# A change to a kernel

A Trainium2 kernel in Tile for eight cores. Each change is traced through the code before it is run; then its result is given, and at the end why.

## The inputs

From the reference program:

~~~python
D_MODEL = 1024
BATCH = 1
SEQ = 512
DEPTH = 1
PLE_DIM = 256
GRID_W = 64
ATTN_HEAD_DIM = 64
ATTN_HEADS = (D_MODEL // 2) // ATTN_HEAD_DIM
ATTN_KV_HEADS = ATTN_HEADS // 4
RET_HEAD_DIM = 128
RET_HEADS = (D_MODEL // 2) // RET_HEAD_DIM
ATTN_Q_W = ATTN_HEADS * ATTN_HEAD_DIM
ATTN_KV_W = ATTN_KV_HEADS * ATTN_HEAD_DIM
RET_W = RET_HEADS * RET_HEAD_DIM
IN_SPLITS = (ATTN_Q_W, ATTN_KV_W, ATTN_KV_W, RET_W, RET_W, RET_W, RET_W, D_MODEL, D_MODEL)
IN_W = ATTN_Q_W + 2 * ATTN_KV_W + 4 * RET_W + 2 * D_MODEL
D_FF = 4 * D_MODEL
Q_BLOCK = 128
RET_CHUNK = 128
ROPE_THETA = 10000.0
NORM_EPS = 1e-6
GN_EPS = 1e-5
kernel_name = "hybrid_gqa_retention_gated_encoder"
_drawn_inputs = setup_float32
def setup_float32(seed: int = 0) -> dict:
    key = jax.random.key(0)
    ks = jax.random.split(key, 20)
    f32 = jnp.float32
    def w(k, shape, fan_in):
        return jax.random.normal(k, shape, f32) * (fan_in ** -0.5)
    def gain(k, shape):
        return 1.0 + 0.05 * jax.random.normal(k, shape, f32)
    gamma0 = 1.0 - 2.0 ** (-5.0 - jnp.arange(RET_HEADS, dtype=f32))
    logit0 = jnp.log(gamma0) - jnp.log1p(-gamma0)
    decay_logit = logit0[None, None, :] + 0.05 * jax.random.normal(ks[5], (DEPTH, 2, RET_HEADS), f32)
    return {
        "x": jax.random.normal(ks[0], (BATCH, SEQ, D_MODEL), f32),
        "p": jax.random.normal(ks[1], (DEPTH, BATCH, SEQ, PLE_DIM), f32),
        "mix_norm": gain(ks[2], (DEPTH, D_MODEL)),
        "w_in": w(ks[3], (DEPTH, D_MODEL, IN_W), D_MODEL),
        "attn_q_norm": gain(ks[4], (DEPTH, ATTN_HEAD_DIM)),
        "attn_k_norm": gain(ks[6], (DEPTH, ATTN_HEAD_DIM)),
        "ret_decay_logit": decay_logit,
        "ret_norm_gain": gain(ks[7], (DEPTH, RET_W)),
        "w_attn_o": w(ks[8], (DEPTH, ATTN_Q_W, D_MODEL), ATTN_Q_W),
        "w_ret_o": w(ks[9], (DEPTH, RET_W, D_MODEL), RET_W),
        "w_out": w(ks[10], (DEPTH, D_MODEL, D_MODEL), D_MODEL),
        "mlp_norm": gain(ks[11], (DEPTH, D_MODEL)),
        "w_up": w(ks[12], (DEPTH, D_MODEL, D_FF), D_MODEL),
        "w_down": w(ks[13], (DEPTH, D_FF, D_MODEL), D_FF),
        "ple_norm": gain(ks[14], (DEPTH, D_MODEL)),
        "w_ple_gate": w(ks[15], (DEPTH, D_MODEL, D_MODEL), D_MODEL),
        "w_ple": w(ks[16], (DEPTH, PLE_DIM, D_MODEL), PLE_DIM),
        "final_norm": gain(ks[17], (D_MODEL,)),
    }
def setup_float32(seed=0):
    import zlib
    import numpy as np
    out = dict(_drawn_inputs(seed))
    spreads = {}
    factors = {'attn_q_norm': 8.0, 'attn_k_norm': 8.0, 'ret_norm_gain': 3.557, 'ple_norm': 27.29}
    for name, (base, spread) in spreads.items():
        noise = np.random.default_rng([zlib.crc32(name.encode()), seed]).standard_normal(out[name].shape)
        drawn = base * np.exp(spread * noise) if base else spread * noise
        out[name] = __import__('jax').numpy.asarray(drawn.astype(out[name].dtype))
    for name, factor in factors.items():
        out[name] = (out[name] * factor).astype(out[name].dtype)
    return out
def setup_inputs():
    return {k: jnp.asarray(v).astype(jnp.bfloat16) for k, v in setup_float32(0).items()}
~~~

## The kernel

This version passes the check below. Parts that the changes do not touch are left out, as marked.

~~~python
import ml_dtypes
import numpy as np
import concourse.bass as bass
from concourse import mybir
from concourse.kernels.custom_comms.operand import DstId, remote_transfer
from concourse.libnrt import PhysicalAddress, get_dma_mask_from_physical, logical_to_physical_core_id
G8 = [list(range(8))]
BF = mybir.dt.bfloat16
F32 = mybir.dt.float32
AF = mybir.ActivationFunctionType
ALU = mybir.AluOpType
AX = mybir.AxisListType
CORES = ("core_a", "core_b", "hbm")
def input_shard_spec():
    return {
        "p": (None, None, CORES, None),
        "w_up": (None, None, CORES),
        "w_down": (None, CORES, None),
    }
def _rope(head_dim):
    n = head_dim // 4
    freqs = (10000.0 ** (-np.arange(n, dtype=np.float32) / n)).astype(np.float32)
    row = np.repeat(np.arange(8, dtype=np.float32), 64)
    col = np.tile(np.arange(64, dtype=np.float32), 8)
    ang = np.concatenate([row[:, None] * freqs, col[:, None] * freqs], -1)
    return np.cos(ang).astype(np.float32), np.sin(ang).astype(np.float32)
def _tables():
# ... lines 28 to 42 left out
                    if it == 0:
                        sel[hf, g % 128, g // 128, p] = 1.0
    bf = ml_dtypes.bfloat16
    return (np.ascontiguousarray(ta.reshape(128, 256)), tq.reshape(256, 256).astype(bf), sel.reshape(256, 256).astype(bf), off.reshape(256, 1))
def kernel(tc, ins, outs):
    nc = tc.nc
    out = outs[0]
    ta_d, tq_d, sel_d, off_d = [nc.inline_tensor(t, name=n) for t, n in zip(_tables(), ("tab_a", "tab_q", "tab_sel", "tab_off"))]
    w_in = ins["w_in"]
    with tc.sbuf_pool(name="sb", bufs=1) as sb, tc.psum_pool(name="psp", bufs=8) as pp, \
            tc.manual_schedule(engines={mybir.EngineType.PE, mybir.EngineType.Activation, mybir.EngineType.DVE, mybir.EngineType.SP, mybir.EngineType.Pool}):
        SHARE = {"rl": "xn", "dn": "hT", "uT": "hTq", "mA": "qa", "mB": "qb", "zg0": "qn", "zg1": "dist",
                 "sm": "CT", "x1p": "ST", "yf": "junk1", "x2": "RB", "sq3": "junk0"}
        def T(shape, dt, name):
            return sb.tile(shape, dt, name=name, tag=SHARE.get(name, name))
        def PS(shape, dt, name):
            return pp.tile(shape, dt, name=name, tag="ps")
        g_rxs = [T([128, 8, 64], BF, f"g_rx{g}") for g in range(2)]
        kv_rx = T([128, 2, 512], BF, "kv_rx")
        oT_rx = T([128, 4, 64], BF, "oT_rx")
        ry_rx = T([128, 8, 32], BF, "ry_rx")
        z_rx = T([128, 4, 8, 2, 64], BF, "z_rx")
        PIECES = [(0, 2), (2, 2), (4, 2), (6, 1), (7, 1)]
        m_rx = [T([128, 8, n, 64], BF, f"m_rx{i}") for i, (_, n) in enumerate(PIECES)]
        out_rx = z_rx[:].rearrange("p a b c d -> p (a b c d)").rearrange("p (r d) -> p r d", r=8)
        shared = [t[:] for t in (kv_rx, *g_rxs, oT_rx, ry_rx, z_rx, *m_rx)]
        ones = T([128, 128], BF, "ones")
        nc.vector.memset(ones[:], 1.0)
        wz = T([128, 512], BF, "wz")
        nc.vector.memset(wz[:], 0.0)
        eps = T([128, 2], F32, "eps")
        nc.vector.memset(eps[:], 1e-6)
        ident = T([128, 128], BF, "ident")
        nc.gpsimd.affine_select(out=ident[:], in_=ones[:], compare_op=ALU.is_equal, fill=0.0, base=0,
                                pattern=[[-1, 128]], channel_multiplier=1)
        xn = T([128, 4, 1024], BF, "xn")
        gn8 = T([8, 128], BF, "gn8")
        gn16 = T([16, 128], BF, "gn16")
        nc.sync.dma_start(out=gn8[0:8, :], in_=ins["mix_norm"][0, :].rearrange("(k p) -> k p", p=128))
        for t in range(4):
            (nc.sync if t == 1 else nc.scalar).dma_start(out=xn[:, t, :], in_=ins["x"][0, t * 128:(t + 1) * 128, :])
        nc.scalar.preload_act_table_set("natural_log_exp_and_others")
        ta = T([128, 4, 2, 32], F32, "ta")
        aqk = T([128, 2, 64], BF, "aqk")
        pid = nc.sync.partition_id()
        vpid = nc.vector.partition_id()
        h = pid // 2
        hf = pid % 2
        kvh = pid // 4
        def wload(dst, col, n):
            nc.sync.dma_start(out=dst, in_=w_in[0, :, bass.ds(col, n)].rearrange("(k p) n -> p k n", p=128))
        wA = T([128, 8, 192], BF, "wA")
        wload(wA[:, :, 0:64], pid * 64, 64)
        wload(wA[:, :, 64:128], kvh * 64 + 512, 64)
        wload(wA[:, :, 128:192], kvh * 64 + 640, 64)
        nc.sync.dma_start(out=ta[:], in_=ta_d[:, :].rearrange("p (a b c) -> p a b c", a=4, b=2))
        nc.sync.dma_start(out=aqk[:, 0, :], in_=ins["attn_q_norm"][0, :].partition_broadcast(128))
        nc.sync.dma_start(out=aqk[:, 1, :], in_=ins["attn_k_norm"][0, :].partition_broadcast(128))
        dl = T([128, 2], BF, "dl")
        nc.sync.dma_start(out=dl[:], in_=ins["ret_decay_logit"][0, :, bass.ds(h, 1)].rearrange("a b -> (a b)").partition_broadcast(128))
        off = T([128, 1], F32, "off")
        nc.sync.dma_start(out=off[:], in_=off_d[bass.ds(hf * 128, 128), :])
        sel = T([128, 2, 128], BF, "sel")
        nc.sync.dma_start(out=sel[:], in_=sel_d[bass.ds(hf * 128, 128), :].rearrange("p (a b) -> p a b", a=2))
        wR = T([128, 8, 256], BF, "wR")
        wload(wR[:, :, 0:128], h * 128 + 1280, 128)
# ... lines 109 to 111 left out
        tqb = T([128, 2, 2, 64], BF, "tqb")
        nc.sync.dma_start(out=tqb[:], in_=tq_d[bass.ds(hf * 128, 128), :].rearrange("p (a b c) -> p a b c", a=2, b=2))
        wQ = T([128, 8, 256], BF, "wQ")
        wload(wQ[:, :, 0:128], h * 128 + 768, 128)
        wload(wQ[:, :, 128:256], h * 128 + 2304, 128)
        rgn = T([128, 128], BF, "rgn")
        nc.sync.dma_start(out=rgn[:], in_=ins["ret_norm_gain"][0, bass.ds(h * 128, 128)].partition_broadcast(128))
        xo = T([64, 1024], BF, "xo")
        nc.sync.dma_start(out=xo[:], in_=ins["x"][0, bass.ds(pid * 64, 64), :])
        wao = T([128, 4, 1024], BF, "wao")
        for j in range(4):
            nc.sync.dma_start(out=wao[:, j, :], in_=ins["w_attn_o"][0, :, :].rearrange("(r j p) n -> j r p n", r=8, j=4)[j])
        wro = T([128, 4, 1024], BF, "wro")
        wout = T([128, 8, 1024], BF, "wout")
        wup = T([128, 8, 512], BF, "wup")
        wdn = T([128, 4, 1024], BF, "wdn")
        wpg = T([128, 8, 1024], BF, "wpg")
        wpl = T([128, 2, 1024], BF, "wpl")
        pn = T([64, 256], BF, "pn")
        fgb = T([128, 512], BF, "fgb")
        def kload(dst, src, i, n, gate=None):
            if gate is not None:
                nc.vector.tensor_copy(out=dst[0:1, i, 0:1], in_=gate)
            nc.sync.dma_start(out=dst[:, i:i + n, :], in_=src[0, i * 128:(i + n) * 128, :].rearrange("(k p) n -> p k n", p=128))
        def load_wout(i, gate=None):
            g, hh = i // 2, i % 2
            dst = wout[:].rearrange("p (b k g) n -> p b g k n", b=2, g=2)[:, hh, g]
            if gate is not None:
                nc.vector.tensor_copy(out=dst[0:1, 0, 0:1], in_=gate)
            nc.sync.dma_start(out=dst, in_=ins["w_out"][0].rearrange("(b k g p) n -> b g p k n", b=2, g=2, p=128)[hh, g])
        for i, n in enumerate(("mlp_norm", "ple_norm")):
            nc.gpsimd.dma_start(out=gn16[i * 8:8 + i * 8, :], in_=ins[n][0, :].rearrange("(k p) -> k p", p=128))
        ident2 = T([128, 128], BF, "ident2")
        nc.gpsimd.tensor_scalar(out=ident2[:], in0=ident[:], scalar1=2.0, scalar2=None, op0=ALU.mult)
        pair = T([128, 128], F32, "pair")
        for a in range(2):
            nc.gpsimd.tensor_copy(out=pair[:, a * 64:a * 64 + 64], in_=ident[:, 0:64])
            nc.gpsimd.tensor_tensor(out=pair[:, a * 64:a * 64 + 64], in0=pair[:, a * 64:a * 64 + 64], in1=ident[:, 64:128], op=ALU.add)
        mhalf = T([128, 64], F32, "mhalf")
        nc.gpsimd.memset(mhalf[:], -0.5)
        def rsqrt_pool(dst, src, n, p=128):
            nc.gpsimd.tensor_tensor(out=dst, in0=src, in1=mhalf[0:p, 0:n], op=ALU.pow)
        def rsqrt_act(dst, src, scale):
            nc.scalar.activation(out=dst, in_=src, func=AF.Ln, scale=scale, bias=eps[:, 0:1])
            nc.scalar.activation(out=dst, in_=dst, func=AF.Exp, scale=-0.5)
        dist = T([128, 1024], F32, "dist")
        for a in range(2):
            nc.gpsimd.iota(dist[:, a * 512:a * 512 + 512].rearrange("p (b c d) -> p b c d", b=2, c=8), pattern=[[-256, 2], [64, 8], [1, 32]], base=-32 * a,
                           channel_multiplier=-1, allow_small_or_imprecise_dtypes=True)
        vv = T([128, 4, 65], BF, "vv")
        nc.gpsimd.memset(vv[:, :, 64:65], 1.0)
        qkT = T([65, 2, 512], BF, "qkT")
        nc.gpsimd.memset(qkT[64:65, 1, :], 1.0)
        def warm(n):
            pw = PS([128, 512], F32, "warm_ps")
            for i in range(n):
                nc.tensor.matmul(pw[:], ones[:], wz[:], start=True, stop=True)
        warm(7)
        with tc.collective(replica_groups=G8, shared_outs=shared, sems=5 + 4 + len(PIECES) + 4) as cc:
            sems = list(cc.sems)
            def send(dst, src, **kw):
                s = sems.pop(0)
                inc = cc.remote_dma_broadcast_einops(dst, src, remote_sem=s, **kw)
                cc.wait_inc(s, inc, acquire=[dst])
            def share2(dst, src):
                sem = sems.pop(0)
                for arm in tc.SwitchCoreId([mybir.EngineType.Pool], n=512):
                    rank = arm.logical % 8
                    transfers = []
                    for i, r in enumerate((rank, rank ^ 1)):
                        to = logical_to_physical_core_id(arm.logical - rank + r, arm.node_id_4, trn_type="TRN2")
                        pa = PhysicalAddress.from_phys(to)
                        mask = get_dma_mask_from_physical(arm.pa.phys, to)
                        mask = sum(1 << e for e in [e for e in range(16) if mask >> e & 1][i * 8:i * 8 + 8])
                        transfers.append(remote_transfer(dst_ids=[DstId(rid=pa.rid, pnc=pa.pnc)], dma_engine_mask=mask, remote_sem=sem.sem,
                                                         src=src, dst=dst[:, rank % 2]))
                    cc.remote_dma_fused(transfers)
                cc.wait_inc(sem, 16, acquire=[dst])
            QUARTER = [(slice(c * 64, c * 64 + 64), slice(e * 256, e * 256 + 256)) for e in range(2) for c in range(2)]
            def gather0(dst, src):
                four = [sems.pop(0) for _ in range(4)]
                for arm in tc.SwitchCoreId([mybir.EngineType.Pool], n=512):
                    rank = arm.logical % 8
# ... lines 195 to 197 left out
                    mask = sum(1 << e for e in [e for e in range(16) if mask >> e & 1][:8])
                    for i, sem in enumerate(four):
                        c2, ch = QUARTER[i]
                        cc.remote_dma(dst[c2, rank, ch], src[c2, ch], remote_sem=sem, pid=pa.pnc, routing_id=pa.rid, dma_engine_mask=mask)
                    if rank == 0:
                        for i, sem in enumerate(four):
                            c2, ch = QUARTER[i]
                            cc.wait_inc(sem, 64, acquire=[dst[c2, :, ch]])
            gf = T([128, 24], F32, "gf")
            gps = PS([128, 8], BF, "gps")
# ... lines 208 to 213 left out
            def sq_act(t):
                nc.scalar.activation(out=junk[0][:], in_=xn[:, t, :], func=AF.Square, accum_out=ss1[:, t:t + 1])
            def sq_dve(t):
                nc.vector.scalar_tensor_tensor(out=junk[1][:], in0=xn[:, t, :], scalar=1.0, in1=xn[:, t, :], op0=ALU.mult,
                                               op1=ALU.mult, accum_out=ss1[:, t:t + 1])
            def xT(kt):
                ps = PS([128, 512], BF, "xT_ps")
                for t in range(4):
                    nc.tensor.transpose(ps[:, t * 128:(t + 1) * 128], xn[:, t, kt * 128:(kt + 1) * 128], ident[:])
                if kt % 3 == 0:
                    nc.scalar.activation(out=hT[:, kt, :], in_=ps[:], func=AF.Copy, scale=gf[:, kt:kt + 1])
                else:
                    nc.vector.tensor_scalar(out=hT[:, kt, :], in0=ps[:], scalar1=gf[:, kt:kt + 1], scalar2=None, op0=ALU.mult)
            warm(4)
            sq_act(0)
            sq_dve(1)
# ... lines 230 to 233 left out
            rsqrt_act(rstd1[:], ss1[:], 1.0 / 1024)
            warm(2)
            CT = T([128, 4, 2, 64], F32, "CT")
            ST = T([128, 4, 2, 64], F32, "ST")
            def tabA():
                for i in range(2):
                    g1 = aqk[:, i, 0:32].unsqueeze(1).broadcast_to([128, 4, 32])
                    g2 = aqk[:, i, 32:64].unsqueeze(1).broadcast_to([128, 4, 32])
                    nc.vector.tensor_tensor(out=CT[:, :, i, 0:32], in0=ta[:, :, 0, :], in1=g1, op=ALU.mult)
                    nc.gpsimd.tensor_tensor(out=CT[:, :, i, 32:64], in0=ta[:, :, 0, :], in1=g2, op=ALU.mult)
                    nc.vector.scalar_tensor_tensor(out=ST[:, :, i, 0:32], in0=ta[:, :, 1, :], scalar=-1.0, in1=g2, op0=ALU.mult, op1=ALU.mult)
                    nc.gpsimd.tensor_tensor(out=ST[:, :, i, 32:64], in0=ta[:, :, 1, :], in1=g1, op=ALU.mult)
            sqj = T([128, 4, 2, 64], F32, "sqj")
            ssq = T([128, 4, 2], F32, "ssq")
# ... lines 248 to 253 left out
            def projA(t):
                ps = psA[t]
                for kt in range(8):
                    nc.tensor.matmul(ps[:], hT[:, kt, t * 128:(t + 1) * 128], wA[:, kt, :], start=(kt == 0), stop=(kt == 7))
            def statA(t):
                nc.scalar.activation(out=sqj[:, t], in_=psA[t][:, 0:128].rearrange("p (a d) -> p a d", a=2), func=AF.Square, scale=rstd1[:, t:t + 1])
            def sumA(hh):
                s2 = slice(hh * 2, hh * 2 + 2)
                nc.vector.tensor_reduce(out=ssq[:, s2], in_=sqj[:, s2], axis=AX.X, op=ALU.add)
            def normA(hh):
                s2 = slice(hh * 2, hh * 2 + 2)
                rsqrt_act(rqk[:, s2], ssq[:, s2], 1.0 / 64)
                nc.vector.tensor_tensor(out=rqk[:, s2], in0=rqk[:, s2], in1=rstd1[:, s2].unsqueeze(2).broadcast_to([128, 2, 2]), op=ALU.mult)
                for t in (hh * 2, hh * 2 + 1):
                    nc.vector.tensor_tensor(out=qn[:, t], in0=psA[t][:, 0:128].rearrange("p (a d) -> p a d", a=2),
                                            in1=rqk[:, t].unsqueeze(2).broadcast_to([128, 2, 64]), op=ALU.mult)
            def evacV(t):
                nc.scalar.activation(out=vv[:, t, 0:64], in_=psA[t][:, 128:192], func=AF.Copy, scale=rstd1[:, t:t + 1])
            def ropeA(hh):
                s2 = slice(hh * 2, hh * 2 + 2)
                nc.vector.tensor_tensor(out=qa[:, s2], in0=qn[:, s2], in1=CT[:, s2], op=ALU.mult)
                nc.vector.tensor_tensor(out=qb[:, s2, :, 0:32], in0=qn[:, s2, :, 32:64], in1=ST[:, s2, :, 0:32], op=ALU.mult)
                nc.vector.tensor_tensor(out=qb[:, s2, :, 32:64], in0=qn[:, s2, :, 0:32], in1=ST[:, s2, :, 32:64], op=ALU.mult)
                nc.vector.tensor_tensor(out=qr[:, s2], in0=qa[:, s2], in1=qb[:, s2], op=ALU.add)
            def transA(hh):
                pt = PS([64, 2, 256], BF, "qkT_ps")
                for t2 in range(2):
                    t = hh * 2 + t2
                    for a in range(2):
                        nc.tensor.transpose(pt[:, a, t2 * 128:(t2 + 1) * 128], qr[:, t, a, :], ident[:])
                nc.vector.tensor_copy(out=qkT[0:64, :, hh * 256:(hh + 1) * 256], in_=pt[:])
# ... lines 285 to 289 left out
            def rope128(dst, a, b, src, tab, n):
                half = lambda ap, i: ap[:, :, i * 64:(i + 1) * 64]
                c2 = tab[:, :, 0, :].unsqueeze(2).broadcast_to([128, n, 2, 64])
                nc.vector.tensor_tensor(out=a.rearrange("p t (a d) -> p t a d", a=2), in0=src.rearrange("p t (a d) -> p t a d", a=2), in1=c2, op=ALU.mult)
# ... lines 294 to 298 left out
            def projK(it):
                ps = psK[it] = PS([128, 256], F32, "K_ps")
                for kt in range(8):
                    nc.tensor.matmul(ps[:], hTq[:, kt, it * 4:(it + 1) * 4, :].rearrange("p s r -> p (s r)"), wR[:, kt, :], start=(kt == 0), stop=(kt == 7))
            def evacK(it):
                ps = psK[it]
                r = rstdq[:, it:it + 1]
                nc.scalar.activation(out=rkf[:, it, :], in_=ps[:, 0:128], func=AF.Copy, scale=r)
                nc.scalar.activation(out=kx[:, 256 + it * 128:384 + it * 128], in_=ps[:, 128:256], func=AF.Copy, scale=r)
            def transK():
                pk = PS([128, 256], BF, "rkT_ps")
                for it in range(2):
                    nc.tensor.transpose(pk[:, it * 128:(it + 1) * 128], kr[:, it, :], ident[:])
                nc.scalar.copy(out=kx[:, 0:256], in_=pk[:])
                share2(kv_rx[:], kx[:])
            negm = T([128, 4], BF, "negm")
            PT = T([128, 4, 512], BF, "PT")
            def scoreS(t):
                ps = PS([128, 512], F32, "S_ps")
                nc.tensor.matmul(ps[:], qkT[0:64, 0, t * 128:(t + 1) * 128], qkT[0:64, 1, :], start=True, stop=True)
                nc.vector.tensor_reduce(out=negm[:, t:t + 1], in_=ps[:], axis=AX.X, op=ALU.max, negate=True)
            def rowmax(hh):
                psm = PS([1, 256], F32, "m_ps")
                for t2 in range(2):
                    t = hh * 2 + t2
                    nc.tensor.matmul(psm[:, t2 * 128:(t2 + 1) * 128], negm[:, t:t + 1], ident[:], start=True, stop=True)
                nc.scalar.copy(out=qkT[64:65, 0, hh * 256:hh * 256 + 256], in_=psm[:])
# ... lines 326 to 347 left out
            def transO():
                pst = PS([64, 512], BF, "oT_ps")
                for t in range(4):
                    nc.tensor.transpose(pst[:, t * 128:(t + 1) * 128], on[:, t, :], ident[:])
                nc.scalar.copy(out=oT[:], in_=pst[:])
                send(oT_rx[:], oT[:], rearrange="R (j p) (S f) -> S (R p) j f", sizes={"j": 4, "p": 16})
# ... lines 354 to 358 left out
            def decay_a():
                nc.scalar.activation(out=da[:], in_=dl[:], func=AF.Abs)
                nc.scalar.activation(out=da[:], in_=da[:], func=AF.Exp, scale=-1.0)
                nc.scalar.activation(out=da[:], in_=da[:], func=AF.Ln, bias=1.0)
            def decay():
                nc.vector.scalar_tensor_tensor(out=lg[:], in0=dl[:], scalar=0.0, in1=da[:], op0=ALU.min, op1=ALU.subtract)
                nc.vector.tensor_scalar(out=cst[:, 0:1], in0=off[:], scalar1=-1.0, scalar2=None, op0=ALU.mult)
                nc.vector.scalar_tensor_tensor(out=cst[:, 1:2], in0=lg[:, 0:1], scalar=-1.0, in1=lg[:, 1:2], op0=ALU.mult, op1=ALU.subtract)
                nc.vector.tensor_tensor(out=cst[:, 2:3], in0=cst[:, 0:1], in1=lg[:, 1:2], op=ALU.mult)
                nc.gpsimd.tensor_scalar(out=dw[:], in0=dist[:], scalar1=cst[:, 0:1], scalar2=cst[:, 1:2], op0=ALU.min, op1=ALU.mult)
                nc.gpsimd.tensor_scalar(out=dist[:], in0=dist[:], scalar1=lg[:, 0:1], scalar2=None, op0=ALU.mult)
            rgnh = T([128, 128], F32, "rgnh")
            def decay2():
                nc.gpsimd.tensor_tensor(out=dw[:], in0=dist[:], in1=dw[:], op=ALU.add)
            def decay_exp():
                nc.scalar.activation(out=Dm[:].rearrange("p a b -> p (a b)"), in_=dw[:], func=AF.Exp, bias=cst[:, 2:3])
            hTq = T([128, 8, 8, 32], BF, "hTq")
            vhf = vpid % 2
            def copyQ(i):
                nc.vector.tensor_copy(out=hTq[:, i * 4:(i + 1) * 4], in_=hT[:, i * 4:(i + 1) * 4, :].rearrange("p k (s r) -> p k s r", s=8)[:, :, :, bass.ds(vhf * 32, 32)])
# ... lines 379 to 382 left out
            def splitR():
                nc.vector.tensor_copy(out=rhl[:, :, 0], in_=rstd1[:])
                nc.vector.tensor_tensor(out=rhl[:, :, 1], in0=rstd1[:], in1=rhl[:, :, 0], op=ALU.subtract)
            def statQ():
                psr = PS([128, 2, 2], F32, "rq_ps")
                for it in range(2):
                    for tt in range(2):
                        nc.tensor.matmul(psr[:, it, :], sel[:, tt, :], rhl[:, it * 2 + tt, :], start=(tt == 0), stop=(tt == 1))
                nc.vector.tensor_reduce(out=rstdq[:], in_=psr[:], axis=AX.X, op=ALU.add)
            psQ = {}
            def projQ(it):
                ps = psQ[it] = PS([128, 256], F32, "Q_ps")
                for kt in range(8):
                    nc.tensor.matmul(ps[:], hTq[:, kt, it * 4:(it + 1) * 4, :].rearrange("p s r -> p (s r)"), wQ[:, kt, :], start=(kt == 0), stop=(kt == 7))
            def evacQ(it):
                ps = psQ[it]
                nc.scalar.activation(out=rqf[:, it, :], in_=ps[:, 0:128], func=AF.Copy, scale=rstdq[:, it:it + 1])
                nc.scalar.activation(out=rgf[:, it, :], in_=ps[:, 128:256], func=AF.Copy, scale=rstdq[:, it:it + 1])
# ... lines 401 to 404 left out
            def transQ():
                pq = PS([128, 256], BF, "rqT_ps")
                for it in range(2):
                    nc.tensor.transpose(pq[:, it * 128:(it + 1) * 128], qr2[:, it, :], ident[:])
                nc.vector.tensor_copy(out=rqT[:], in_=pq[:])
            RS = T([128, 4, 256], BF, "RS")
            def scoreR(j2):
                ps = PS([128, 2, 256], F32, "R_ps")
                for j in range(2):
                    jt = j2 * 2 + j
                    nc.tensor.matmul(ps[:, j, :], kv_rx[:, j2, j * 128:(j + 1) * 128], rqT[:], start=True, stop=True)
                nc.vector.tensor_tensor(out=RS[:, j2 * 2:j2 * 2 + 2, :], in0=ps[:], in1=Dm[:, j2 * 2:j2 * 2 + 2, :], op=ALU.mult)
# ... lines 417 to 425 left out
            def silu_a():
                nc.gpsimd.tensor_scalar(out=rgnh[:], in0=rgn[:], scalar1=0.5, scalar2=None, op0=ALU.mult)
                nc.gpsimd.tensor_tensor(out=rgh[:], in0=rgf[:], in1=rgnh[:].unsqueeze(1).broadcast_to([128, 2, 128]), op=ALU.mult)
            def silu_b():
                nc.scalar.activation(out=thg[:], in_=rgf[:], func=AF.Tanh, scale=0.5)
                nc.vector.scalar_tensor_tensor(out=gsl[:], in0=thg[:], scalar=1.0, in1=rgh[:], op0=ALU.add, op1=ALU.mult)
            psY = []
            def retY():
                psy = PS([128, 2, 128], F32, "y_ps")
                psY.append(psy)
                for it in range(2):
                    for jt in range(4):
                        nc.tensor.matmul(psy[:, it, :], RS[:, jt, it * 128:(it + 1) * 128], kv_rx[:, jt // 2, 256 + jt % 2 * 128:384 + jt % 2 * 128], start=(jt == 0), stop=(jt == 3))
# ... lines 439 to 447 left out
            def retN():
                psy = psY[0]
                for it in range(2):
                    nc.vector.scalar_tensor_tensor(out=ryn[:, it, :], in0=psy[:, it, :], scalar=mv[:, it, 0:1], in1=gsl[:, it, :],
                                                   op0=ALU.subtract, op1=ALU.mult)
            def retD():
                for it in range(2):
                    nc.vector.tensor_scalar(out=dgy[:, it, :], in0=ident[:], scalar1=grs[:, it:it + 1], scalar2=None, op0=ALU.mult)
            def transY():
                psyt = PS([128, 256], F32, "yT_ps")
                for it in range(2):
                    nc.tensor.matmul(psyt[:, it * 128:(it + 1) * 128], ryn[:, it, :], dgy[:, it, :], start=True, stop=True)
                nc.vector.tensor_copy(out=ryT[:], in_=psyt[:])
                send(ry_rx[:], ryT[:], rearrange="R p (S f) -> S p R f")
            dg = T([128, 4, 128], BF, "dg")
            RB = T([128, 512], F32, "RB")
            tg = T([128, 2, 512], BF, "tg")
            ev = lambda ap, g: ap.rearrange("p (a b) f -> p a b f", b=2)[:, :, g, :]
            def rowBg():
                for t in range(4):
                    nc.vector.tensor_scalar(out=dg[:, t, :], in0=ident[:], scalar1=rstd1[:, t:t + 1], scalar2=None, op0=ALU.mult)
            def rowB():
                RBp = PS([128, 512], F32, "RB_ps")
                for t in range(4):
                    nc.tensor.matmul(RBp[:, t * 128:(t + 1) * 128], ones[:], dg[:, t, :], start=True, stop=True)
                nc.scalar.copy(out=RB[:], in_=RBp[:])
            psG = [None, None]
            def sendG(g):
                send(g_rxs[g][:], tg[:, g, :], rearrange="R p (S f) -> S p R f")
            def projG(g, half):
                if half == 0:
                    psG[g] = PS([128, 512], F32, "G_ps")
                ps = psG[g]
                for kt in range(half * 4, half * 4 + 4):
                    nc.tensor.matmul(ps[:], wG[:, kt, g * 128:(g + 1) * 128], hT[:, kt, :], start=(kt == 0), stop=(kt == 7))
            zgs = [T([128, 512], F32, f"zg{g}") for g in range(2)]
            def gateZ(g):
                nc.vector.tensor_tensor(out=zgs[g][:], in0=psG[g][:], in1=RB[:], op=ALU.mult)
            def gateT(g):
                nc.scalar.activation(out=tg[:, g, :], in_=zgs[g][:], func=AF.Tanh, scale=0.5)
                sendG(g)
            def gps2():
                gp = PS([128, 16], BF, "gps2")
                nc.tensor.transpose(gp[:], gn16[:], ident[0:16, 0:16])
                nc.vector.tensor_copy(out=gf[:, 8:24], in_=gp[:])
            copyQ(0)
            copyQ(1)
# ... lines 495 to 527 left out
            rope128(kr[:], ka[:], kb[:], rkf[:], tqb[:], 2)
            kload(wro, ins["w_ret_o"], 0, 2, kr[0:1, 1, 0:1])
            projQ(0)
            scoreS(0)
# ... lines 532 to 534 left out
            transK()
            kload(wro, ins["w_ret_o"], 2, 2, kx[0:1, 0:1])
            for i in range(3):
                load_wout(i)
            kload(wup, ins["w_up"], 0, 4)
            scoreS(3)
            evacQ(0)
# ... lines 542 to 565 left out
            retD()
            transY()
            transO()
            gateZ(1)
            gateT(1)
            pxo = PS([128, 8, 64], BF, "xoT_ps")
            for kt in range(8):
                nc.tensor.transpose(pxo[:, kt, :], xo[:, kt * 128:(kt + 1) * 128], ident[0:64, 0:64])
            warm(3)
            xoT = T([128, 8, 64], BF, "xoT")
            nc.scalar.copy(out=xoT[:], in_=pxo[:])
            mg = T([128, 8, 64], BF, "mg")
            mA = T([128, 8, 64], F32, "mA")
            mB = T([128, 2, 4, 64], F32, "mB")
            pr = [PS([128, 4, 64], F32, f"Br_ps{i}") for i in range(2)]
            pa = [PS([128, 4, 64], F32, f"Ba_ps{i}") for i in range(2)]
            load_wout(3, ryT[0:1, 0:1])
            kload(wup, ins["w_up"], 4, 4)
            warm(3)
            for g in range(2):
                for m4 in range(4):
                    m = m4 * 2 + g
                    for kt in range(4):
                        nc.tensor.matmul(pr[g][:, m4, :], wro[:, kt, m * 128:(m + 1) * 128],
                                         ry_rx[:, kt * 2:kt * 2 + 2, :].rearrange("p a r -> p (a r)"), start=(kt == 0), stop=(kt == 3))
                for m4 in range(4):
                    m = m4 * 2 + g
                    for kt in range(4):
                        nc.tensor.matmul(pa[g][:, m4, :], wao[:, kt, m * 128:(m + 1) * 128], oT_rx[:, kt, :], start=(kt == 0), stop=(kt == 3))
                nc.vector.scalar_tensor_tensor(out=mB[:, g], in0=g_rxs[g][:, 4:8], scalar=1.0, in1=pr[g][:], op0=ALU.add, op1=ALU.mult)
                nc.vector.scalar_tensor_tensor(out=ev(mA[:], g), in0=g_rxs[g][:, 0:4], scalar=1.0, in1=pa[g][:], op0=ALU.add, op1=ALU.mult)
                nc.vector.tensor_tensor(out=ev(mg[:], g), in0=ev(mA[:], g), in1=mB[:, g], op=ALU.add)
            gh = T([128, 8], F32, "gh")
            nc.vector.tensor_scalar(out=gh[:], in0=gf[:, 8:16], scalar1=0.5, scalar2=None, op0=ALU.mult)
            pc = [PS([128, 2, 64], F32, f"C_ps{i}") for i in range(4)]
            z = T([128, 8, 64], BF, "z")
            x1 = T([128, 8, 64], F32, "x1")
            sq1 = T([128, 8, 64], BF, "sq1")
            for m in range(8):
                nc.tensor.matmul(pc[m // 2][:, m % 2, :], ident2[:], xoT[:, m, :], start=(m % 2 == 0), stop=False)
            for k4 in range(2):
                for m in range(8):
                    for kt in range(k4, 8, 2):
                        nc.tensor.matmul(pc[m // 2][:, m % 2, :], wout[:, kt, m * 128:(m + 1) * 128], mg[:, kt, :], start=False, stop=(kt == 7 and m % 2 == 1))
                    if k4 == 1 and m % 2 == 1:
                        i = m // 2
                        nc.vector.tensor_tensor(out=z[:, m - 1:m + 1, :], in0=pc[i][:], in1=gh[:, m - 1:m + 1].unsqueeze(2).broadcast_to([128, 2, 64]), op=ALU.mult)
                        send(z_rx[:, i], z[:, i * 2:i * 2 + 2], repeat="R p k f -> S p R k f")
            for i in range(4):
                sl = slice(i * 2, i * 2 + 2)
                nc.scalar.activation(out=sq1[:, sl], in_=pc[i][:], func=AF.Square, scale=0.5)
                nc.scalar.mul(out=x1[:, sl], in_=pc[i][:], mul=0.5)
            nc.sync.dma_start(out=pn[:], in_=ins["p"][0, 0, :, :])
            for i in range(2):
                kload(wdn, ins["w_down"], i * 2, 2, z[0:1, 7, 0:1])
            for i in range(2):
                nc.sync.dma_start(out=fgb[i * 64:(i + 1) * 64, :], in_=ins["final_norm"][i * 512:(i + 1) * 512].partition_broadcast(64))
            for i in range(4):
                kload(wpg, ins["w_ple_gate"], i * 2, 2, z[0:1, 7, 0:1])
            kload(wpl, ins["w_ple"], 0, 2, z[0:1, 7, 0:1])
            r1sq = T([128, 64], F32, "r1sq")
            def stat1():
                ps1 = PS([128, 64], F32, "ss1_ps")
                for kt in range(8):
                    nc.tensor.matmul(ps1[:], ones[:], sq1[:, kt, :], start=(kt == 0), stop=(kt == 7))
                nc.vector.tensor_scalar(out=r1sq[:], in0=ps1[:], scalar1=1.0 / 1024, scalar2=1e-6, op0=ALU.mult, op1=ALU.add)
                nc.vector.reciprocal(out=r1sq[:], in_=r1sq[:])
            pu = [PS([128, 512], F32, f"u_ps{d}") for d in range(4)]
            uT = T([128, 4, 512], BF, "uT")
            rl = T([128, 4, 512], F32, "rl")
            def up(i, d):
                for k2 in range(2):
                    kt = i * 2 + k2
                    nc.tensor.matmul(pu[d][:].rearrange("p (r f) -> p r f", r=8), wup[:, kt, d * 128:(d + 1) * 128], z_rx[:, i, :, k2, :],
                                     start=(kt == 0), stop=(kt == 7))
            def relu2(d):
                nc.scalar.activation(out=rl[:, d, :], in_=pu[d][:], func=AF.Relu)
                nc.vector.tensor_tensor(out=uT[:, d, :], in0=rl[:, d, :], in1=rl[:, d, :], op=ALU.mult)
            warm(4)
            for i in range(2):
                for d in range(4):
                    up(i, d)
                if i == 0:
                    stat1()
            for d in range(4):
                up(2, d)
                up(3, d)
                relu2(d)
            for kt in range(8):
                nc.vector.tensor_scalar(out=wpg[:, kt, :], in0=wpg[:, kt, :], scalar1=gf[:, 16 + kt:17 + kt], scalar2=None, op0=ALU.mult)
            z2 = T([128, 8, 64], BF, "z2")
            sq2 = T([128, 8, 64], BF, "sq2")
            sm = T([128, 8, 64], F32, "sm")
            x1p = T([128, 8, 64], F32, "x1p")
            dn = T([128, 8, 512], BF, "dn")
            psD = [None] * 8
            def down(m, ds):
                if psD[m] is None:
                    psD[m] = PS([128, 512], F32, "d_ps")
                ps = psD[m]
                for d in ds:
                    nc.tensor.matmul(ps[:], wdn[:, d, m * 128:(m + 1) * 128], uT[:, d, :], start=(d == 0), stop=(d == 3))
                if ds[-1] == 3:
                    nc.scalar.copy(out=dn[:, m, :], in_=ps[:])
            def sendD(i):
                m0, n = PIECES[i]
                send(m_rx[i][:], dn[:, m0:m0 + n, :], rearrange="R p m (S f) -> S p R m f")
            pe_ = PS([128, 8, 64], F32, "E_ps")
            ps2 = PS([64, 1], F32, "ss2_ps")
            def reduce(i):
                m0, n = PIECES[i]
                sl = slice(m0, m0 + n)
                r1b = r1sq[:].unsqueeze(1).broadcast_to([128, n, 64])
                if i < 3:
                    nc.vector.tensor_reduce(out=sm[:, sl], in_=m_rx[i][:].rearrange("p r m f -> p m f r"), axis=AX.X, op=ALU.add)
                    nc.vector.tensor_tensor(out=sm[:, sl], in0=sm[:, sl], in1=r1b, op=ALU.mult)
                else:
                    ps = PS([128, n, 64], F32, "rs_ps")
                    for r in range(8):
                        nc.tensor.matmul(ps[:], ident[:], m_rx[i][:, r], start=(r == 0), stop=(r == 7))
                    nc.vector.tensor_tensor(out=sm[:, sl], in0=ps[:], in1=r1b, op=ALU.mult)
                nc.vector.tensor_tensor(out=z2[:, sl], in0=sm[:, sl], in1=x1[:, sl], op=ALU.add)
            def reduceA(i):
                m0, n = PIECES[i]
                sl = slice(m0, m0 + n)
                nc.scalar.activation(out=sq2[:, sl], in_=z2[:, sl], func=AF.Square)
            def gateE(i):
                m0, n = PIECES[i]
                for kt in range(m0, m0 + n):
                    for m in range(8):
                        nc.tensor.matmul(pe_[:, m, :], wpg[:, kt, m * 128:(m + 1) * 128], z2[:, kt, :], start=(kt == 0 and m == 0), stop=(kt == 7 and m == 7))
            def sumE(i):
                m0, n = PIECES[i]
                for kt in range(m0, m0 + n):
                    nc.tensor.matmul(ps2[:], sq2[:, kt, :], ones[:, 0:1], start=(kt == 0), stop=(kt == 7))
            pleh = T([128, 8, 64], BF, "pleh")
            def ple():
                ppt = PS([128, 2, 64], BF, "pT_ps")
                for kt in range(2):
                    nc.tensor.transpose(ppt[:, kt, :], pn[:, kt * 128:(kt + 1) * 128], ident[0:64, 0:64])
                pT = T([128, 2, 64], BF, "pT")
                nc.scalar.copy(out=pT[:], in_=ppt[:])
                return pT
            def ple2(pT):
                ppl = PS([128, 8, 64], F32, "ple_ps")
                for m in range(8):
                    for kt in range(2):
                        nc.tensor.matmul(ppl[:, m, :], wpl[:, kt, m * 128:(m + 1) * 128], pT[:, kt, :], start=(kt == 0), stop=(kt == 1))
                nc.scalar.mul(out=pleh[:], in_=ppl[:], mul=0.5)
            def addP():
                nc.gpsimd.tensor_tensor(out=x1p[:], in0=x1[:], in1=pleh[:], op=ALU.add)
            ALL = (0, 1, 2, 3)
            down(0, (0, 1, 2))
            down(1, (0, 1, 2))
            down(0, (3,))
            down(1, (3,))
            sendD(0)
            down(2, ALL)
            pT = ple()
            down(3, ALL)
            sendD(1)
            reduce(0)
            down(4, ALL)
            down(5, ALL)
            sendD(2)
            reduceA(0)
            reduce(1)
            ple2(pT)
            down(6, ALL)
            sendD(3)
            reduceA(1)
            down(7, ALL)
            sendD(4)
            addP()
            fg32 = T([128, 512], BF, "fg32")
            nc.gpsimd.tensor_scalar(out=fg32[:], in0=fgb[:], scalar1=32.0, scalar2=None, op0=ALU.mult)
            reduce(2)
            reduceA(2)
            gateE(0)
            gateE(1)
            sumE(0)
            reduce(3)
            reduceA(3)
            sumE(1)
            sumE(2)
            reduce(4)
            reduceA(4)
            gateE(2)
            gateE(3)
            sumE(3)
            sumE(4)
            gateE(4)
            r2 = T([64, 1], F32, "r2")
            ms2 = T([64, 1], F32, "ms2")
            ms3 = T([128, 1], F32, "ms3")
            nc.vector.tensor_scalar(out=ms2[:], in0=ps2[:], scalar1=1024e-6, scalar2=None, op0=ALU.add)
            rsqrt_pool(r2[:], ms2[:], 1, 64)
            x2 = T([128, 4, 2, 64], BF, "x2")
            nc.vector.tensor_tensor(out=x2[:].rearrange("p a b f -> p b a f"), in0=sm[:].rearrange("p (b a) f -> p b a f", b=2),
                                    in1=x1p[:].rearrange("p (b a) f -> p b a f", b=2), op=ALU.add)
            dg2 = T([64, 64], BF, "dg2")
            nc.vector.tensor_scalar(out=dg2[:], in0=ident[0:64, 0:64], scalar1=r2[:, 0:1], scalar2=None, op0=ALU.mult)
            psb = PS([128, 64], F32, "r2b_ps")
            nc.tensor.matmul(psb[:], ones[0:64, :], dg2[:], start=True, stop=True)
            esb = T([128, 8, 64], F32, "esb")
            nc.scalar.copy(out=esb[:], in_=pe_[:])
            pout = [PS([128, 2, 128], F32, f"out_ps{i}") for i in range(2)]
            for kt in range(4):
                nc.tensor.matmul(pout[kt // 2][:, kt % 2, :], x2[:, kt].rearrange("p a b -> p (a b)"), ident[:], start=(kt % 2 == 0), stop=False)
            gt = T([128, 8, 64], F32, "gt")
            gth = T([128, 8, 64], BF, "gth")
            gp = T([128, 4, 2, 64], BF, "gp")
            for hh in range(2):
                s4 = slice(hh * 4, hh * 4 + 4)
                nc.vector.tensor_tensor(out=gt[:, s4], in0=esb[:, s4], in1=psb[:].unsqueeze(1).broadcast_to([128, 4, 64]), op=ALU.mult)
                nc.scalar.activation(out=gth[:, s4], in_=gt[:, s4], func=AF.Tanh, scale=16.0)
            for hh in range(2):
                s4 = slice(hh * 4, hh * 4 + 4)
                nc.vector.tensor_tensor(out=gp[:, :, hh, :], in0=gth[:, s4], in1=pleh[:, s4], op=ALU.mult)
            warm(3)
            for kt in range(4):
                nc.tensor.matmul(pout[kt // 2][:, kt % 2, :], gp[:, kt].rearrange("p a b -> p (a b)"), ident[:], start=False, stop=(kt % 2 == 1))
            r3 = T([128, 1], F32, "r3")
            ss3 = T([128, 2], F32, "ss3")
            sq3 = T([128, 2, 256], F32, "sq3")
            yf = T([128, 2, 256], F32, "yf")
            outn = T([128, 512], BF, "outn")
            ps3 = PS([128, 1], F32, "ss3_ps")
            po = [pout[e][:].rearrange("p a b -> p (a b)") for e in range(2)]
            nc.scalar.activation(out=sq3[:, 0], in_=po[0], func=AF.Square, accum_out=ss3[:, 0:1])
            nc.scalar.activation(out=sq3[:, 1], in_=po[1], func=AF.Square, accum_out=ss3[:, 1:2])
            for e in range(2):
                nc.tensor.matmul(ps3[:], pair[:], ss3[:, e:e + 1], start=(e == 0), stop=(e == 1))
            nc.vector.tensor_tensor(out=yf[:, 0], in0=po[0], in1=fg32[:, 0:256], op=ALU.mult)
            nc.vector.tensor_scalar(out=ms3[:], in0=ps3[:], scalar1=1024e-6, scalar2=None, op0=ALU.add)
            rsqrt_pool(r3[:], ms3[:], 1)
            nc.vector.tensor_tensor(out=yf[:, 1], in0=po[1], in1=fg32[:, 256:512], op=ALU.mult)
            nc.vector.tensor_scalar(out=outn[:, 0:256], in0=yf[:, 0], scalar1=r3[:, 0:1], scalar2=None, op0=ALU.mult)
            nc.scalar.activation(out=outn[:, 256:512], in_=yf[:, 1], func=AF.Copy, scale=r3[:, 0:1])
            gather0(out_rx, outn[:])
            for i, (c2, ch) in enumerate(QUARTER):
                (nc.scalar if i == 1 else nc.sync).dma_start(out=out[0, :, i % 2 * 512 + i // 2 * 256:i % 2 * 512 + i // 2 * 256 + 256].rearrange("(r p) d -> p r d", p=64), in_=out_rx[c2, :, ch])
~~~

## The check

Each version is built for the chip and then run in the instruction-level simulator with its race detector on. The run must end, and the outputs must be finite and agree with the reference within bounds. A version can fail by a data race, a semaphore race, a deadlock, NaN or inf, wrong values, a read of memory that it has not written, or a refusal by the build. The simulator fills memory that was never written with NaN and refuses most reads of bytes that still belong to an earlier tile. Tile gives a tile its slot at its first write; tiles of one tag take their slots in the order in which the code first writes them, while other ready work may be reordered; a deadlock over slots is found when the kernel is built. The race detector takes semaphore waits and drains, with what follows from them, as order. Queue order serves between TensorE's matmuls and transposes, except in the row-tile case below; on another engine it does not order a compute instruction's write after an earlier compute instruction's read, whatever the distance. It also counts as data races, when nothing orders them, two engines on one PSUM bank and 32-partition quadrant, reads included; two matmuls from different row tiles of one tiling mode into one bank and quadrant; and two Pool instructions in which different Q7 cores both read or both write the same 16 partitions, the cores being counted from each operand's start partition. A wait on an engine's compute instruction covers its earlier compute instructions. Most reads of SBUF or PSUM bytes last written under another tensor's name are refused, padding included.

## Change 1, to the kernel above

~~~diff
--- before.py
+++ after.py
@@ -61,11 +61,13 @@
         kv_rx = T([128, 2, 512], BF, "kv_rx")
         oT_rx = T([128, 4, 64], BF, "oT_rx")
         ry_rx = T([128, 8, 32], BF, "ry_rx")
-        z_rx = T([128, 4, 8, 2, 64], BF, "z_rx")
+        ZP = [(0, 1), (1, 1), (2, 2), (4, 2), (6, 2)]
+        z_rx = [T([128, 8, n, 64], BF, f"z_rx{i}") for i, (_, n) in enumerate(ZP)]
+        ZK = [(i, j) for i, (_, n) in enumerate(ZP) for j in range(n)]
         PIECES = [(0, 2), (2, 2), (4, 2), (6, 1), (7, 1)]
         m_rx = [T([128, 8, n, 64], BF, f"m_rx{i}") for i, (_, n) in enumerate(PIECES)]
-        out_rx = z_rx[:].rearrange("p a b c d -> p (a b c d)").rearrange("p (r d) -> p r d", r=8)
-        shared = [t[:] for t in (kv_rx, *g_rxs, oT_rx, ry_rx, z_rx, *m_rx)]
+        out_rx = T([128, 8, 512], BF, "out_rx")[:]
+        shared = [t[:] for t in (kv_rx, *g_rxs, oT_rx, ry_rx, *z_rx, *m_rx)] + [out_rx]
         ones = T([128, 128], BF, "ones")
         nc.vector.memset(ones[:], 1.0)
         wz = T([128, 512], BF, "wz")
@@ -128,7 +130,7 @@
         wpg = T([128, 8, 1024], BF, "wpg")
         wpl = T([128, 2, 1024], BF, "wpl")
         pn = T([64, 256], BF, "pn")
-        fgb = T([128, 512], BF, "fgb")
+        fgb = T([2, 512], BF, "fgb")
         def kload(dst, src, i, n, gate=None):
             if gate is not None:
                 nc.vector.tensor_copy(out=dst[0:1, i, 0:1], in_=gate)
@@ -139,10 +141,14 @@
             if gate is not None:
                 nc.vector.tensor_copy(out=dst[0:1, 0, 0:1], in_=gate)
             nc.sync.dma_start(out=dst, in_=ins["w_out"][0].rearrange("(b k g p) n -> b g p k n", b=2, g=2, p=128)[hh, g])
+        nc.gpsimd.dma_start(out=fgb[:], in_=ins["final_norm"][:].rearrange("(c d) -> c d", c=2))
         for i, n in enumerate(("mlp_norm", "ple_norm")):
             nc.gpsimd.dma_start(out=gn16[i * 8:8 + i * 8, :], in_=ins[n][0, :].rearrange("(k p) -> k p", p=128))
         ident2 = T([128, 128], BF, "ident2")
         nc.gpsimd.tensor_scalar(out=ident2[:], in0=ident[:], scalar1=2.0, scalar2=None, op0=ALU.mult)
+        half = T([2, 128], BF, "half")
+        nc.gpsimd.affine_select(out=half[:], in_=ones[0:2, :], compare_op=ALU.is_ge, fill=0.0, base=0, pattern=[[1, 128]], channel_multiplier=-64)
+        nc.gpsimd.affine_select(out=half[:], in_=half[:], compare_op=ALU.is_ge, fill=0.0, base=63, pattern=[[-1, 128]], channel_multiplier=64)
         pair = T([128, 128], F32, "pair")
         for a in range(2):
             nc.gpsimd.tensor_copy(out=pair[:, a * 64:a * 64 + 64], in_=ident[:, 0:64])
@@ -167,7 +173,7 @@
             for i in range(n):
                 nc.tensor.matmul(pw[:], ones[:], wz[:], start=True, stop=True)
         warm(7)
-        with tc.collective(replica_groups=G8, shared_outs=shared, sems=5 + 4 + len(PIECES) + 4) as cc:
+        with tc.collective(replica_groups=G8, shared_outs=shared, sems=5 + 5 + len(PIECES) + 4) as cc:
             sems = list(cc.sems)
             def send(dst, src, **kw):
                 s = sems.pop(0)
@@ -575,13 +581,15 @@
             xoT = T([128, 8, 64], BF, "xoT")
             nc.scalar.copy(out=xoT[:], in_=pxo[:])
             mg = T([128, 8, 64], BF, "mg")
-            mA = T([128, 8, 64], F32, "mA")
-            mB = T([128, 2, 4, 64], F32, "mB")
+            mA = T([128, 8, 64], BF, "mA")
+            mB = T([128, 2, 4, 64], BF, "mB")
             pr = [PS([128, 4, 64], F32, f"Br_ps{i}") for i in range(2)]
             pa = [PS([128, 4, 64], F32, f"Ba_ps{i}") for i in range(2)]
             load_wout(3, ryT[0:1, 0:1])
             kload(wup, ins["w_up"], 4, 4)
-            warm(3)
+            kload(wpl, ins["w_ple"], 0, 1)
+            nc.sync.dma_start(out=pn[:], in_=ins["p"][0, 0, :, :])
+            warm(1)
             for g in range(2):
                 for m4 in range(4):
                     m = m4 * 2 + g
@@ -610,19 +618,18 @@
                     if k4 == 1 and m % 2 == 1:
                         i = m // 2
                         nc.vector.tensor_tensor(out=z[:, m - 1:m + 1, :], in0=pc[i][:], in1=gh[:, m - 1:m + 1].unsqueeze(2).broadcast_to([128, 2, 64]), op=ALU.mult)
-                        send(z_rx[:, i], z[:, i * 2:i * 2 + 2], repeat="R p k f -> S p R k f")
+                        for j, (m0, n) in enumerate(ZP):
+                            if m0 in (m - 1, m):
+                                send(z_rx[j][:], z[:, m0:m0 + n], repeat="R p k f -> S p R k f")
             for i in range(4):
                 sl = slice(i * 2, i * 2 + 2)
                 nc.scalar.activation(out=sq1[:, sl], in_=pc[i][:], func=AF.Square, scale=0.5)
                 nc.scalar.mul(out=x1[:, sl], in_=pc[i][:], mul=0.5)
-            nc.sync.dma_start(out=pn[:], in_=ins["p"][0, 0, :, :])
             for i in range(2):
                 kload(wdn, ins["w_down"], i * 2, 2, z[0:1, 7, 0:1])
-            for i in range(2):
-                nc.sync.dma_start(out=fgb[i * 64:(i + 1) * 64, :], in_=ins["final_norm"][i * 512:(i + 1) * 512].partition_broadcast(64))
             for i in range(4):
                 kload(wpg, ins["w_ple_gate"], i * 2, 2, z[0:1, 7, 0:1])
-            kload(wpl, ins["w_ple"], 0, 2, z[0:1, 7, 0:1])
+            kload(wpl, ins["w_ple"], 1, 1, z[0:1, 7, 0:1])
             r1sq = T([128, 64], F32, "r1sq")
             def stat1():
                 ps1 = PS([128, 64], F32, "ss1_ps")
@@ -633,25 +640,26 @@
             pu = [PS([128, 512], F32, f"u_ps{d}") for d in range(4)]
             uT = T([128, 4, 512], BF, "uT")
             rl = T([128, 4, 512], F32, "rl")
-            def up(i, d):
-                for k2 in range(2):
-                    kt = i * 2 + k2
-                    nc.tensor.matmul(pu[d][:].rearrange("p (r f) -> p r f", r=8), wup[:, kt, d * 128:(d + 1) * 128], z_rx[:, i, :, k2, :],
+            def up(k2, d):
+                for kt in k2:
+                    i, j = ZK[kt]
+                    nc.tensor.matmul(pu[d][:].rearrange("p (r f) -> p r f", r=8), wup[:, kt, d * 128:(d + 1) * 128], z_rx[i][:, :, j, :],
                                      start=(kt == 0), stop=(kt == 7))
             def relu2(d):
                 nc.scalar.activation(out=rl[:, d, :], in_=pu[d][:], func=AF.Relu)
                 nc.vector.tensor_tensor(out=uT[:, d, :], in0=rl[:, d, :], in1=rl[:, d, :], op=ALU.mult)
             warm(4)
-            for i in range(2):
-                for d in range(4):
-                    up(i, d)
-                if i == 0:
-                    stat1()
             for d in range(4):
-                up(2, d)
-                up(3, d)
+                up((0,), d)
+            for d in range(4):
+                up((1,), d)
+            stat1()
+            for d in range(4):
+                up((2, 3), d)
+            for d in range(4):
+                up((4, 5, 6, 7), d)
                 relu2(d)
-            for kt in range(8):
+            def scaleG(kt):
                 nc.vector.tensor_scalar(out=wpg[:, kt, :], in0=wpg[:, kt, :], scalar1=gf[:, 16 + kt:17 + kt], scalar2=None, op0=ALU.mult)
             z2 = T([128, 8, 64], BF, "z2")
             sq2 = T([128, 8, 64], BF, "sq2")
@@ -699,6 +707,11 @@
                 for kt in range(m0, m0 + n):
                     nc.tensor.matmul(ps2[:], sq2[:, kt, :], ones[:, 0:1], start=(kt == 0), stop=(kt == 7))
             pleh = T([128, 8, 64], BF, "pleh")
+            fg32 = T([128, 512], BF, "fg32")
+            def fgain():
+                psf = PS([128, 512], F32, "fg_ps")
+                nc.tensor.matmul(psf[:], half[:], fgb[:], start=True, stop=True)
+                nc.scalar.mul(out=fg32[:], in_=psf[:], mul=32.0)
             def ple():
                 ppt = PS([128, 2, 64], BF, "pT_ps")
                 for kt in range(2):
@@ -715,6 +728,8 @@
             def addP():
                 nc.gpsimd.tensor_tensor(out=x1p[:], in0=x1[:], in1=pleh[:], op=ALU.add)
             ALL = (0, 1, 2, 3)
+            for kt in range(6):
+                scaleG(kt)
             down(0, (0, 1, 2))
             down(1, (0, 1, 2))
             down(0, (3,))
@@ -725,20 +740,21 @@
             down(3, ALL)
             sendD(1)
             reduce(0)
+            fgain()
             down(4, ALL)
             down(5, ALL)
             sendD(2)
             reduceA(0)
             reduce(1)
+            scaleG(6)
+            scaleG(7)
             ple2(pT)
             down(6, ALL)
             sendD(3)
-            reduceA(1)
             down(7, ALL)
             sendD(4)
+            reduceA(1)
             addP()
-            fg32 = T([128, 512], BF, "fg32")
-            nc.gpsimd.tensor_scalar(out=fg32[:], in0=fgb[:], scalar1=32.0, scalar2=None, op0=ALU.mult)
             reduce(2)
             reduceA(2)
             gateE(0)
@@ -755,6 +771,7 @@
             sumE(3)
             sumE(4)
             gateE(4)
+            warm(1)
             r2 = T([64, 1], F32, "r2")
             ms2 = T([64, 1], F32, "ms2")
             ms3 = T([128, 1], F32, "ms3")
~~~

### Trace

1. Hunks in order.
 - `z_rx` becomes five tiles `[128, 8, n, 64]`. `out_rx`, formerly a view of `z_rx`, becomes its own 8192-byte tile and joins `shared`.
 - `fgb` shrinks to `[2, 512]`, is loaded on the Pool queue, and gets a `half` mask.
 - `sems` goes from 5+4+5+4 to 5+5+5+4.
 - `mA` and `mB` become BF.
 - `wpl` row 0 and `pn` load earlier, and a warm shrinks.
 - The z sends iterate `ZP`. The old `fgb` loads go, and `wpl` row 1 stays gated.
 - `up` takes kt tuples through `ZK`, and the `stat1` call leaves the loop.
 - `scaleG` is split 6+2. `fgain` replaces the Pool multiply. `reduceA(1)` moves, and a `warm(1)` is added.

2. Sends and semaphores. At m=1, `m0 in (m - 1, m)` picks m0=0 and m0=1, sending `z[:, 0:1]` and `z[:, 1:2]`. At m=3 it picks m0=2 with n=2, at m=5 m0=4, and at m=7 m0=6. That is five sends. Other pops are share2 1, oT 1, ry 1, tg 2, m_rx 5 and gather0 4, so 19 against 5+5+5+4=19. The list matches.

3. Does `ZK` map kt correctly? ZK = (0,0),(1,0),(2,0),(2,1),(3,0),(3,1),(4,0),(4,1). kt=0 reads `z_rx[0][:, :, 0, :]`, kt=3 reads tile 2 column 1 (z column 3), and kt=7 reads tile 4 column 1 (z column 7). Each d receives kt 0..7 with start at 0 and stop at 7, in its own 2 KiB bank. The receiving waits acquire each `z_rx[j]`, and the reads carry that name.

4. PSUM slots around the new `up` order. The four pc banks, a warm bank and four pu banks compete for eight slots, then ps1. The pc banks are released by the ACT `Square` and `mul` lines, issued earlier and dependent on no `up`. The warm bank has no reader and falls free after its matmuls. `stat1` on PE waits for `sq1`, from those same ACT lines. There is no cycle.

5. `half`. The first select keeps j - 64p >= 0; the second keeps 63 - j + 64p >= 0. Row 0 is one on 0..63 and row 1 on 64..127. The second select reads what the first wrote on partitions 0 and 1, both on Q7 core 0, and Tile orders that pair. `rope128` has a local `half` and `projG` a parameter of that name; neither rebinds the tile in the printed lines.

6. `fgain`. K=2, M=128, N=512 gives one full F32 bank. lhsT and rhs both start at partition 0. Partition p receives row p//64 of `fgb`, that is `final_norm` from (p//64)·512, as the old broadcasts gave. ACT reads PSUM and writes bf16 to SBUF, which is legal. Psf is released by its `mul`, and the matmul waits on the Pool DMA and the selects, both issued far earlier. `fg32` is read only in the yf lines, after it.

7. `mA`/`mB` in BF: these are elementwise ops with no accumulator output. The two rounded terms add into `mg`, which was already bf16, so the added error is of the same size as the existing rounding. In the shared tags `qa` and `qb`, `mA` and `mB` only need fewer bytes. This looks harmless to the bounds.

8. `wpl` and `pn`. Row 0 is written only by the early DMA and row 1 by the gate copy and then the later DMA; `ple2` reads both through tracked writes. Nothing earlier occupied these names. The ungated loads replace no needed wait.

9. `scaleG`. kt 0..5 are scaled before the downs, and 6 and 7 after `reduce(1)`. The first `gateE` reading kt=6 is `gateE(3)`, issued much later on PE, and the DVE scaling waits on nothing from it. `reduceA(1)` still precedes `sumE(1)`. The added `warm(1)` follows `gateE(4)`, with pe_ and ps2 live and banks free.

10. Space. `out_rx` adds 8192 bytes and `half` 256 bytes per partition. The large printed tiles suggest a total some way under about 208 KiB; the exact total cannot be formed with lines left out.

11. Who writes `out_rx` before its first read, on every core? The end is `gather0(out_rx, outn[:])`, then `QUARTER` DMAs with `in_=out_rx[c2, :, ch]`. In gather0 each rank sends `dst[c2, rank, ch]` to one target `pa`, and only `if rank == 0` executes `cc.wait_inc(sem, 64, acquire=...)`. The lines that set `pa` are left out. But 64 at rank 0 is 8 senders times the 8 engines kept by `[:8]`, and each sender issues one `remote_dma` per semaphore. So every quarter goes to rank 0 alone.

12. Do the last DMAs run on rank 0 alone? The `for i, (c2, ch)` loop stands outside `SwitchCoreId`, with no condition, on the scalar and sync queues. Cores 1..7 therefore also read all of `out_rx`: 128 partitions by 8 by 512 bf16.

13. What did those cores read formerly? `out_rx` viewed `z_rx[:]`, whose 8192 bytes per partition the four z sends filled on every core ("R p k f -> S p R k f" gives all eight ranks' data everywhere). The read returned old but written, finite bytes. The new `out_rx` has its own name and tag (not in `SHARE`), no memset and no local write. Listing it in `shared` names a remote destination; no printed line fills it.

14. Could bytes arrive on core 3, say? Its own `dst[c2, 3, ch]` lands at `pa`, which is rank 0. No peer targets core 3 with `out_rx`. So on core 3 the first `out[0, :, 0:256]` DMA reads never-written bytes, which the simulator holds as NaN. This is the same on every schedule.

15. Weighing. Slots, semaphores, indices, operands and moved loads close. The one fault found is certain by the printed lines: cores 1..7 read `out_rx` with no writer, because the alias to `z_rx` was what had filled those bytes. It is met at the last output DMAs. It should be reported as a read of unwritten memory; a report as NaN in an output is the nearest alternative. A pass remains possible only if the other cores' copies are ignored. The forecast is a failure by an unwritten read.

Verdict before the run: it reads memory that it has not written, or goes out of bounds (chance of passing: 27 in 100).

### Result

The version was refused by the build.

~~~text
ValueError: Not enough space for pool "sb" with 213.28125 kb per partition, max_allocated=0 in MemoryType.SB. There was 207.8740234375 kb per partition left
Pool allocated at kernel.py:64
~~~

## Trying a fix

Pool "sb" needs 213.28125 kb per partition and has 207.8740234375 kb, so it is 5.41 kb over. Every tag there is resident (`bufs=1`). The five `z_rx` tiles hold 8 rows of 8*64 bf16, 8192 bytes together, as the single tile did. `half` adds 256 bytes. The line `out_rx = T([128, 8, 512], BF, "out_rx")[:]` adds another 8192 bytes, which were formerly a view of `z_rx`, and sets the fault off. Step 10 judged the sum without its total. A repair has to return at least 5.41 kb. Laying the five pieces in one tile and viewing it again as `out_rx` returns 8 kb. It also cures the fault of steps 11 to 14, which sharing with a tile unwritten on cores 1 to 7 would leave.

~~~diff
--- before.py
+++ after.py
@@ -63,10 +63,11 @@
         ry_rx = T([128, 8, 32], BF, "ry_rx")
         ZP = [(0, 1), (1, 1), (2, 2), (4, 2), (6, 2)]
-        z_rx = [T([128, 8, n, 64], BF, f"z_rx{i}") for i, (_, n) in enumerate(ZP)]
+        z_all = T([128, 4096], BF, "z_rx")
+        z_rx = [z_all[:, m0 * 512:(m0 + n) * 512].rearrange("p (r k f) -> p r k f", r=8, k=n) for m0, n in ZP]
         ZK = [(i, j) for i, (_, n) in enumerate(ZP) for j in range(n)]
         PIECES = [(0, 2), (2, 2), (4, 2), (6, 1), (7, 1)]
         m_rx = [T([128, 8, n, 64], BF, f"m_rx{i}") for i, (_, n) in enumerate(PIECES)]
-        out_rx = T([128, 8, 512], BF, "out_rx")[:]
-        shared = [t[:] for t in (kv_rx, *g_rxs, oT_rx, ry_rx, *z_rx, *m_rx)] + [out_rx]
+        out_rx = z_all[:].rearrange("p (r d) -> p r d", r=8)
+        shared = [t[:] for t in (kv_rx, *g_rxs, oT_rx, ry_rx, z_all, *m_rx)]
         ones = T([128, 128], BF, "ones")
         nc.vector.memset(ones[:], 1.0)
@@ -621,5 +622,5 @@
                         for j, (m0, n) in enumerate(ZP):
                             if m0 in (m - 1, m):
-                                send(z_rx[j][:], z[:, m0:m0 + n], repeat="R p k f -> S p R k f")
+                                send(z_rx[j], z[:, m0:m0 + n], repeat="R p k f -> S p R k f")
             for i in range(4):
                 sl = slice(i * 2, i * 2 + 2)
~~~

The total falls by 8 kb to 205.28125, below 207.8740234375. The five pieces are disjoint and cover all 4096 columns, so each core's last DMAs read bytes written under the same name. Reuse on rank 0 stays ordered: a peer's `outn` needs rank 0's `m_rx` pieces, which follow every `up` read. The risks are the remote send accepting a rearranged slice with n=1, and a fault in the moved work that the build refusal hid. Both look small. Chance of passing: 84 in 100.

The patched version passed the check.

The run confirms that the pool fits once `out_rx` is a view again; it was not run on a chip. The patch cures the space fault and adds no wait of its own. It gives up the separate `out_rx` buffer and keeps the five z pieces. It also restores written bytes under the last reads on cores 1 to 7, but no run showed the fault of steps 11 to 14, so its cure is not tested alone.

## Why change 1 failed

The message gives the rule: the pool must fit the space left; and with `bufs=1` Tile makes each tag as large as its largest tile. Formerly the view of `z_rx` gave `out_rx` its bytes at no cost. `mA` and `mB` shrink inside the shared tags `qa` and `qb`, which likely frees nothing. The growth is thus 8448 bytes, or 8.25 kb, and the earlier kernel likely had about 2.84 kb spare.

On a chip. The build refuses this version, so no program exists and nothing reaches a chip.

The trace in hindsight. Step 10 went wrong: "The large printed tiles suggest a total some way under about 208 KiB". It counted the growth correctly but never added the rest.

The printed declarations alone, with `hT`, `junk`, `qa`, `qb` and `qn` sized by their sharers or uses, come to about 189 KiB after the change. Uses show more: `wG` with 4096 bytes, `dw` and `Dm` with 1024 elements each, and `kx`, `qr`, `oT` and some fifteen tiles of 256 elements. With `dw`, `qa` and `qb` in F32 that likely passes the limit. So 8.25 KiB could not be waved through.

Step 15 inherits the error: a build refusal precedes any read.

Steps 11 to 14 named a second fault, unwritten `out_rx` on cores 1 to 7. That rank 0 is the only target rests on the left-out lines that set `pa` and on the count of 64, and the failing version was never run.

To carry over. When a change turns an alias of a large buffer into a tile of its own in a nearly full SBUF pool, add up the pool in bytes, taking unprinted shapes from their uses, before accepting the growth.
